# Hybrid transformer layer: RMSNorm, RWKV scan, sliding attention, merge, expert mixture

A Trainium2 kernel in Tile, and a series of changes to it. Each change is traced through the code, then its result is given.

The first block normalises `x` in four quarters of 512 tokens, transposes them on the tensor engine and stores each as an `F32R` pair (rounded part and remainder) in the tiles `hq[0]` to `hq[3]`. The loop over fourteen column blocks multiplies all four quarters by the RWKV weights, and in its early trips copies quarters to the DRAM tile `hT_d`. Later `dense()`, a generator advanced by `fill` between the steps of the scan, computes the attention and gate projections one quarter at a time, starting from `hk0` and reloading `hk[a]` from `hT_d` for the next quarter. Attention, the merge, the second norm and the experts follow. Tile dependencies, slots per tag and generated semaphores order the engines and the DMAs.

## The inputs

The reference program's inputs, by name, type and shape:

~~~text
x: float32 [1, 2048, 1024]
positions: int32 [1, 2048]
norm1_g: float32 [1, 1024]
w_in: float32 [1, 1024, 6144]
mu_prev: float32 [1, 1792]
mu_next: float32 [1, 1792]
w_decay0: float32 [1, 2, 512]
w_decay_up: float32 [1, 2, 64, 512]
a_gate0: float32 [1, 2, 512]
a_gate_up: float32 [1, 2, 64, 512]
g_up: float32 [1, 128, 512]
k_k: float32 [1, 512]
k_a: float32 [1, 512]
r_k: float32 [1, 8, 64]
gn_w: float32 [1, 512]
gn_b: float32 [1, 512]
w_rwkv_out: float32 [1, 512, 1024]
q_norm_g: float32 [1, 64]
k_norm_g: float32 [1, 64]
w_attn_out: float32 [1, 256, 1024]
b_merge: float32 [1, 2, 1024]
w_out: float32 [1, 1024, 1024]
norm2_g: float32 [1, 1024]
w_router_group: float32 [1, 1024, 4]
b_router_group: float32 [1, 4]
w_router_expert: float32 [1, 1024, 32]
b_router_expert: float32 [1, 32]
w_gate: float32 [1, 32, 1024, 512]
w_up: float32 [1, 32, 1024, 512]
w_down: float32 [1, 32, 512, 1024]
~~~

## The kernel

This version passes the check below. Parts that the changes do not touch are left out, as marked.

~~~python
import math
from contextlib import ExitStack
from itertools import chain
import concourse.bass as bass
import concourse.tile as tile
from concourse import mybir
from concourse._compat import with_exitstack
F32 = mybir.dt.float32
F32R = mybir.dt.float32r
I32 = mybir.dt.int32
U32 = mybir.dt.uint32
AF = mybir.ActivationFunctionType
OP = mybir.AluOpType
AX = mybir.AxisListType
PSUM = bass.MemoryType.PSUM
DRAM = bass.MemoryType.DRAM
T = 2048
D = 1024
KT = D // 128
NT = T // 128
H = 8
N = 64
HD = H * N
CH = 32
RC = 1792
AC = 2304
AH = 4
NE = 32
DE = 512
EPS = 1e-6
GN_EPS = 64e-5
CS = 11
FILL_PREP, FILL_FIRST, FILL_STEP, FILL_INV, FILL_LAST = 4, 6.5, (3.1, 3.1, 3.1), 6.5, 2.5
@with_exitstack
def hybrid_layer_kernel(ctx, tc, x, positions, norm1_g, w_in, mu_prev, mu_next, w_decay0, w_decay_up, a_gate0,
                        a_gate_up, g_up, k_k, k_a, r_k, gn_w, gn_b, w_rwkv_out, q_norm_g, k_norm_g, w_attn_out,
                        b_merge, w_out, norm2_g, w_router_group, b_router_group, w_router_expert, b_router_expert,
                        w_gate, w_up, w_down, out):
    nc = tc.nc
    V, S, G, PE = nc.vector, nc.scalar, nc.gpsimd, nc.tensor
    ctx.enter_context(nc.allow_low_precision("float32r parts of an exact float32 split"))
    counter = [0]
    def mk(pool, shape, dt, tag=None, **kw):
        counter[0] += 1
        return pool.tile(shape, dt, tag=tag or f"u{counter[0]}", name=f"{tag or 'u'}_{counter[0]}", **kw)
    def pool(name, bufs=1, space=None, stack=None, **kw):
        if space is not None:
            kw["space"] = space
        return (stack or ctx).enter_context(tc.tile_pool(name=name, bufs=bufs, **kw))
    dram = pool("dram", space=DRAM)
    def scratch(name, shape, dt=F32):
        return mk(dram, shape, dt, tag=name)
    xf = x.rearrange("b (i p) d -> (b i) p d", p=128)
    xq = x[0].rearrange("(q m j) d -> q j m d", q=4, j=4)
    winT = w_in[0].rearrange("(k p) c -> p k c", p=128)
    hT_d = scratch("hT_d", [4, 128, 4, 2, 2, 512], F32R)
    rkk_d = scratch("rkk_d", [12, 128, T])
    v_d = scratch("v_d", [T, HD])
    y_d = scratch("y_d", [2, T, HD])
    qkv_d = scratch("qkv_d", [3, T, 768])
    g_d = scratch("g_d", [16, 128, T])
    o_d = scratch("o_d", [3, T, 264])
    x2_d = out[0]
    h2_d = scratch("h2_d", [T + 1, D])
    inv_d = scratch("inv_d", [H, T])
    bon_d = scratch("bon_d", [2, H, T])
    cst = pool("cst")
    ident = mk(cst, [128, 128], F32, "ident")
    V.memset(ident, 1.0)
    G.affine_select(ident, ident, pattern=[[-1, 128]], compare_op=OP.is_equal, fill=0.0, base=0, channel_multiplier=1)
    stS = ctx.enter_context(ExitStack())
    sxp = pool("sxp", 1, None, stS, side="right")
    P = mk(sxp, [128, 72], F32, "prmT")
    DP = mk(sxp, [128, 64], F32, "drv")
    blk = mk(cst, [128, 2], F32, "blk")
    V.memset(blk, 0.0)
    V.memset(blk[0:64, 0:1], 1.0)
    V.memset(blk[64:128, 1:2], 1.0)
    def rsqrt(pl, y, v, shape, tag):
        t = mk(pl, shape, F32, tag)
        V.tensor_scalar(y.bitcast(I32), v.bitcast(I32), 1, None, op0=OP.logical_shift_right)
        V.tensor_scalar(y.bitcast(I32), y.bitcast(I32), -1, 0x5F3759DF, op0=OP.mult, op1=OP.add)
        for _ in range(3):
            V.tensor_tensor(t, y, y, op=OP.mult)
            V.scalar_tensor_tensor(t, t, -0.5, v, op0=OP.mult, op1=OP.mult)
            V.scalar_tensor_tensor(y, t, 1.5, y, op0=OP.add, op1=OP.mult)
    hp2 = pool("hp2", 1, None, stS, side="right")
    wp2 = pool("wp2", 1, None, stS, side="right")
    NRAW, NWH = 2, 5
    trig = mk(sxp, [128, 4, 4, 16], F32, "trig")
    sx = mk(sxp, [128, T], F32, "xwa")
    sg_d = scratch("sg_d", [128, T])
    def by_residue(ap):
        return ap.rearrange("p (j m) -> p j m", j=4)
    def natural(ap):
        return ap.rearrange("p (m j) -> p j m", j=4)
    def quarter(pl, tag, **kw):
        return [mk(pl, [128, 2, 2, 512], F32R, tag + (str(a) if not kw else ""), **kw) for a in range(4)]
    def columns(c, a):
        raw = mk(wp2, [128, KT // 2, 128], F32, "raw2", bufs=NRAW)
        (nc.sync if c % 2 else nc.scalar).dma_start(raw, winT[:, 4 * a:4 * a + 4, c * 128:(c + 1) * 128])
        wh = mk(wp2, [128, 2, KT // 2, 128], F32R, "wh2", bufs=NWH)
        S.activation(wh[:, 0], raw, AF.Copy)
        V.tensor_tensor(wh[:, 1], raw, wh[:, 0], op=OP.subtract)
        return wh
    def parameters(pl):
        prow = mk(pl, [72, 128], F32, "prow", bufs=1)
        r0 = 0
        for ap, n in ((mu_prev[0].rearrange("(c p) -> c p", p=128), 14),
                      (mu_next[0].rearrange("(c p) -> c p", p=128), 14),
                      (w_decay0[0].rearrange("d (c p) -> (d c) p", p=128), 8),
                      (a_gate0[0].rearrange("d (c p) -> (d c) p", p=128), 8),
                      (k_k[0].rearrange("(c p) -> c p", p=128), 4),
                      (k_a[0].rearrange("(c p) -> c p", p=128), 4),
                      (r_k[0].rearrange("(c e) n -> c (e n)", e=2), 4),
                      (b_merge[0].rearrange("e (c p) -> (e c) p", p=128), 16)):
            nc.sync.dma_start(prow[r0:r0 + n], ap)
            r0 += n
        pP = mk(ps1, [128, 72], F32, "tp")
        PE.transpose(pP, prow, ident[:72, :72])
        V.tensor_copy(P, pP)
        V.tensor_tensor(DP[:, 0:14], P[:, 0:14], P[:, 14:28], op=OP.add)
        V.tensor_scalar(DP[:, 0:14], DP[:, 0:14], -1.0, 1.0, op0=OP.mult, op1=OP.add)
        V.tensor_scalar(DP[:, 14:30], P[:, 28:44], 0.5, None, op0=OP.mult)
        V.tensor_scalar(DP[:, 30:34], P[:, 48:52], -0.5, 1.0, op0=OP.mult, op1=OP.add)
        V.tensor_scalar(DP[:, 34:38], P[:, 48:52], 0.5, None, op0=OP.mult)
        V.tensor_scalar(DP[:, 38:54], P[:, 56:72], 0.5, None, op0=OP.mult)
    first = []
    with ExitStack() as st:
        ps1 = pool("ps1", 2, PSUM, st)
        ps2 = pool("ps2", 2, PSUM, st)
        hp = pool("hT", 1, None, st)
        hq = [quarter(hp2, "hk", bufs=4) if q == 0 else quarter(hp, f"hq{q}") for q in range(3)]
        hk0 = hq[0]
        upu = pool("upu", 1, None, st)
        s0 = ExitStack()
        xa = pool("xa", 4, None, s0)
        with ExitStack() as s1:
            psj = pool("psj", 1, PSUM, s1)
            xp = pool("xp", 2, None, s1, side="right")
            g1 = mk(xp, [128, D], F32, "gb", bufs=1)
            grow = mk(xp, [1, D + 128], F32, "grow", bufs=1)
            nc.sync.dma_start(grow[:, 0:D], norm1_g[0:1, :])
            V.memset(grow[:, D:], 1.0)
            for f in range(2):
                pg = mk(ps1, [128, 512], F32, "tp")
                PE.matmul(pg, grow[:, D:], grow[:, f * 512:(f + 1) * 512], start=True, stop=True)
                V.tensor_copy(g1[:, f * 512:(f + 1) * 512], pg)
            for i2 in range(NT // 2):
                q, j0 = i2 // 2, i2 % 2 * 2
                if i2 == 6:
                    s0.close()
                    hq.append(quarter(pool("hT3", 1, None, st), "hq3"))
                if i2 == 1:
                    parameters(xp)
                if i2 in (2, 3):
                    first.append(columns(4, i2 - 2))
                xt = mk(xa if i2 < 6 else xp, [128, 2, D], F32, "xt")
                ss = mk(xp, [128, 2], F32, "ss")
                for j in range(2):
                    (nc.sync if j % 2 else nc.scalar).dma_start(xt[:, j], xq[q, j0 + j])
                for j in range(2):
                    junk = mk(psj, [128, D], F32, "jk")
                    S.activation(junk, xt[:, j], AF.Square, accum_out=ss[:, j:j + 1])
                V.tensor_scalar(ss, ss, 1.0 / D, EPS, op0=OP.mult, op1=OP.add)
                rs = mk(xp, [128, 2], F32, "rs")
                rsqrt(xp, rs, ss, [128, 2], "rq")
                for j in range(2):
                    V.scalar_tensor_tensor(xt[:, j], xt[:, j], rs[:, j:j + 1], g1, op0=OP.mult, op1=OP.mult)
                for k2 in range(KT // 2):
                    pt = mk(ps1, [128, 2, 256], F32, "tp")
                    for kk in range(2):
                        for j in range(2):
                            k = 2 * k2 + kk
                            PE.transpose(pt[:, kk, j * 128:(j + 1) * 128], xt[:, j, k * 128:(k + 1) * 128], ident)
                    hv = hq[q][k2][:, :, :, j0 * 128:j0 * 128 + 256]
                    S.activation(hv[:, :, 0], pt, AF.Copy)
                    V.tensor_tensor(hv[:, :, 1], pt, hv[:, :, 0], op=OP.subtract)
        with ExitStack() as s1:
            tp0 = pool("tp0", 1, None, s1, side="right")
            zr = mk(tp0, [1, D], F32, "zr")
            V.memset(zr, 0.0)
            nc.sync.dma_start(h2_d[T:T + 1], zr)
            posi = mk(tp0, [4, 512], I32, "posi")
            nc.sync.dma_start(posi, positions[0].rearrange("(q t) -> q t", q=4))
            posf = mk(tp0, [4, 512], F32, "posf")
            V.tensor_copy(posf, posi)
            posT = mk(tp0, [128, 4, 4], F32, "posT")
            pt = mk(ps1, [128, 4, 4], F32, "tp")
            for j in range(4):
                perm = mk(tp0, [4, 128], F32, "perm", bufs=2)
                V.tensor_copy(perm, posf[:, j::4])
                PE.transpose(pt[:, j], perm, ident[:4, :4])
            V.tensor_copy(posT.rearrange("p q j -> p j q"), pt)
            ang = mk(tp0, [128, 16, 8], F32, "ang")
            pv = posT.rearrange("p q j -> p (q j)")
            for f in range(8):
                V.tensor_scalar(ang[:, :, f], pv, 500000.0 ** (-f / 8.0), None, op0=OP.mult)
            kq = mk(tp0, [128, 16, 8], F32, "kq")
            V.tensor_scalar(kq, ang, 1.0 / (2.0 * math.pi), 12582912.0, op0=OP.mult, op1=OP.add)
            V.tensor_scalar(kq, kq, -12582912.0, None, op0=OP.add)
            for c in (6.28125, 1.93500518798828125e-3, 3.01991598196752e-7):
                V.scalar_tensor_tensor(ang, kq, -c, ang, op0=OP.mult, op1=OP.add)
            for lim, op in ((math.pi, OP.is_gt), (-math.pi, OP.is_lt)):
                V.tensor_scalar(kq, ang, lim, -2.0 * lim, op0=op, op1=OP.mult)
# ... lines 206 to 212 left out
        up = pool("up", 1, None, st, side="right")
        ssq = mk(ps1, [128, 512], F32, "ssq", bufs=1)
        def normalise(pr):
            for i4 in range(4):
                ts_ = slice(i4 * 512, (i4 + 1) * 512)
                kr = mk(up, [128, 512], F32, "vs", bufs=2)
                nc.sync.dma_start(kr, rkk_d[4 + pr, :, ts_])
                ib = mk(up, [128, 512], F32, "vs", bufs=2)
                for e in range(2):
                    nc.scalar.dma_start(ib[e * 64:(e + 1) * 64],
                                        inv_d[2 * pr + e:2 * pr + e + 1, ts_].to_broadcast([64, 512]))
                V.scalar_tensor_tensor(kr, ib, P[:, 44 + pr:45 + pr], kr, op0=OP.mult, op1=OP.mult)
                nc.sync.dma_start(rkk_d[8 + pr, :, ts_], kr)
        for n_, c in enumerate([4, 5, 6, 7, 12, 13, 0, 1, 2, 3, 8, 9, 10, 11]):
            whs = [columns(c, a) for a in range(2)] if n_ else first
            u = mk(upu, [128, T + 2], F32, "u", bufs=2)
            V.memset(u[:, 0:1], 0.0)
            V.memset(u[:, T + 1:T + 2], 0.0)
            for q in range(4):
                pp = mk(ps2, [128, 512], F32, "pp", bufs=3)
                n = 0
                for k in range(KT):
                    for a, b in ((0, 0), (0, 1), (1, 0)):
                        PE.matmul(pp, whs[k // 4][:, a, k % 4], hq[q][k // 2][:, k % 2, b], start=n == 0,
                                  stop=n == 3 * KT - 1)
                        n += 1
                S.activation(natural(u[:, 1 + q * 512:1 + (q + 1) * 512]), by_residue(pp), AF.Copy)
            dst = sx if c == 12 else mk(up, [128, T], F32, "m")
            S.activation(dst, u[:, 1:T + 1], AF.Copy, scale=DP[:, c:c + 1])
            V.scalar_tensor_tensor(dst, u[:, 0:T], P[:, c:c + 1], dst, op0=OP.mult, op1=OP.add)
            V.scalar_tensor_tensor(dst, u[:, 2:T + 2], P[:, 14 + c:15 + c], dst, op0=OP.mult, op1=OP.add)
            if c < 8:
                nc.sync.dma_start(rkk_d[c], dst)
            if 4 <= c < 8:
                pr = c - 4
                S.activation(u[:, 0:T], dst, AF.Square, scale=P[:, 44 + pr:45 + pr])
                for i in range(NT):
                    o = ssq[:, :128].rearrange("p (h i) -> p h i", h=H)[:, 2 * pr:2 * pr + 2, i]
                    PE.matmul(o, u[:, i * 128:(i + 1) * 128], blk, start=True, stop=True)
            elif 8 <= c < 12:
                for i4 in range(4):
                    pt = mk(ps1, [128, 512], F32, "tp")
                    for j in range(4):
                        i = i4 * 4 + j
                        PE.transpose(pt[:, j * 128:(j + 1) * 128], dst[:, i * 128:(i + 1) * 128], ident)
                    vs = mk(up, [128, 512], F32, "vs", bufs=2)
                    S.activation(vs, pt, AF.Copy)
                    nc.sync.dma_start(v_d.rearrange("(i p) f -> p i f", p=128)[:, i4 * 4:i4 * 4 + 4,
                                                                              (c - 8) * 128:(c - 7) * 128],
                                      vs.rearrange("p (i f) -> p i f", i=4))
            elif c == 12:
                S.activation(sx[0:64], sx[0:64], AF.Tanh)
            elif c == 13:
                S.activation(dst, dst, AF.Tanh, scale=0.5)
                V.tensor_scalar(dst, dst, 0.5, 0.5, op0=OP.mult, op1=OP.add)
                nc.sync.dma_start(sg_d, dst)
            if c == 7:
                sv = mk(up, [128, 128], F32, "sv")
                V.tensor_scalar(sv, ssq[:, :128], 1e-24, None, op0=OP.max)
                iv = mk(up, [128, 128], F32, "iv")
                rsqrt(up, iv, sv, [128, 128], "rk")
                pt = mk(ps1, [128, 512], F32, "tp")
                PE.transpose(pt[:, :128], iv, ident)
                ivT = mk(up, [128, 128], F32, "ivT")
                V.tensor_copy(ivT, pt[:, :128])
                nc.sync.dma_start(inv_d.rearrange("h (i p) -> (h i) p", p=128), ivT)
            if 1 <= n_ <= 4:
                for a in range(4):
                    G.dma_start(hT_d[n_ - 1, :, a], hq[n_ - 1][a])
            if 5 <= n_ <= 8:
                normalise(n_ - 5)
    NC = T // CH
    stB = ctx.enter_context(ExitStack())
    sc = pool("scan", 1, None, stB)
    wk = pool("wk", 1, None, stB)
    WC = mk(sc, [128, NC, H], F32, "WC")
    qrow = mk(wk, [40, 128], F32, "Zs")
    for d in range(2):
        ds_ = slice(d * 64, d * 64 + 64)
        nc.sync.dma_start(qrow[0:8, ds_], w_decay0[0, d].rearrange("(h n) -> h n", n=N))
        nc.sync.dma_start(qrow[8:16, ds_], a_gate0[0, d].rearrange("(h n) -> h n", n=N))
        nc.sync.dma_start(qrow[16:24, ds_], k_a[0].rearrange("(h n) -> h n", n=N))
        nc.sync.dma_start(qrow[24:32, ds_], k_a[0].rearrange("(h n) -> h n", n=N))
        nc.sync.dma_start(qrow[32:40, ds_], r_k[0])
    Q = mk(sc, [128, 40], F32, "Q")
    upw = mk(sc, [128, 2, HD], F32, "upw")
    nc.sync.dma_start(upw[0:64], w_decay_up[0].rearrange("d p c -> p d c"))
    nc.sync.dma_start(upw[64:128], a_gate_up[0].rearrange("d p c -> p d c"))
    msk = mk(sc, [128, 2, 64], F32, "msk")
    V.memset(msk, 1.0)
    for d in range(2):
        sg = -1 if d == 0 else 1
        for r in range(2):
            blk32 = msk[0:32, d, r * 32:(r + 1) * 32]
            G.affine_select(blk32, blk32, pattern=[[-sg, 32]], compare_op=OP.is_ge, fill=0.0, base=r - 1,
                            channel_multiplier=sg)
# ... lines 309 to 314 left out
    CDEC = -0.5 * math.exp(-0.5)
# ... lines 316 to 320 left out
    pq = mk(psA, [128, 512], F32, "pre", bufs=2)
    PE.transpose(pq[:, :40], qrow, ident[:40, :40])
    V.tensor_scalar(Q[:, 0:16], pq[:, 0:16], 0.5, None, op0=OP.mult)
    V.tensor_scalar(Q[:, 16:24], pq[:, 16:24], -0.5, 1.0, op0=OP.mult, op1=OP.add)
# ... lines 325 to 330 left out
    AR, BT, UV = {}, {}, {}
    MR = [mk(sc, [128, 3, 2, H, 64], F32, f"M{d}") for d in range(2)]
    rkk = rkk_d.rearrange("(w a) (e n) t -> n w a e t", w=3, e=2)
    fl = "p a b -> p (a b)"
    def load_v(i):
        uv = UV[i] = mk(sc, [128, 4, HD], F32, "uv", bufs=2)
        vc = v_d.rearrange("(c s) f -> c s f", s=CH)
        for j in range(4 * i, 4 * i + 4):
            for d, c in enumerate((j, NC - 1 - j)):
                p = c % 2 * 64
                nc.sync.dma_start(uv[p + 32:p + 64, j % 4], vc[c])
    def add_v(i, d):
        uv, M = UV[i], MR[d][:, i % 3]
        pa = mk(psA, [128, 2, H // 2, N], F32, "pre", bufs=2)
        for s in range(4):
            c = s if d == 0 else 3 - s
            for h in range(H):
                p, o = c % 2 * 64, c % 2 * 64 + h % 2 * 32
                PE.matmul(pa[o:o + 32, s // 2, h // 2], M[p + 32:p + 64, c // 2, h, 0:CH],
                          uv[p + 32:p + 64, s, h * N:(h + 1) * N], start=True, stop=True)
        for p in range(2):
            s = p if d == 0 else 1 - p
            for e in range(2):
                o = p * 64 + e * 32
                S.activation(uv[p * 64:p * 64 + 32, s::2].rearrange("p s (h e n) -> p s h e n", e=2, n=N)[:, :, :, e],
                             pa[o:o + 32], AF.Copy)
    def prep(i, hh):
        ti = (i, NT - 1 - i)
        tk = [slice(t * 128, (t + 1) * 128) for t in ti]
        ld = mk(wk, [128, 3, 4, 128], F32, "ld", bufs=1)
        for d in range(2):
            for w in range(3):
                nc.sync.dma_start(ld[d * 64:(d + 1) * 64, w].rearrange("n (a e) t -> n a e t", e=2),
                                  rkk[:, w, 2 * hh:2 * hh + 2, :, tk[d]])
        r, k, kk = (ld[:, w] for w in range(3))
        t = [mk(wk, [128, 4, 128], F32, f"t{m}") for m in range(2)]
        for m in range(2):
            z = mk(psA, [128, 4, 128], F32, "pre", bufs=2)
            for h4 in range(4):
                h = hh * 4 + h4
                for d in range(2):
                    PE.matmul(z[d * 64:(d + 1) * 64, h4], upw[m * 64:(m + 1) * 64, d, h * 64:(h + 1) * 64],
                              sx[m * 64:(m + 1) * 64, tk[d]], start=True, stop=True)
            for h4 in range(4):
                o = 8 * m + hh * 4 + h4
                S.activation(t[m][:, h4], z[:, h4], AF.Tanh, scale=0.5, bias=Q[:, o:o + 1])
            yield
        lw, ta = t
# ... lines 379 to 385 left out
        wi = mk(wk, [128, 4, 128], F32, "wi")
        S.activation(wi, lw, AF.Exp, scale=-1.0)
        S.activation(lw, lw, AF.Exp)
        hs = slice(hh * 4, hh * 4 + 4)
        S.activation(WC[0:64, 4 * i:4 * i + 4, hs].rearrange("p c h -> p h c"), cs[0:64, :, CH - 1::CH], AF.Exp)
        for c in range(4):
            j = 4 * i + 2 - c
            if j >= 0:
                S.activation(WC[64:128, j, hs], cs[64:128, :, c * CH + CH - 1], AF.Exp, scale=-1.0)
        yield
        kf = mk(wk, [128, 4, 128], F32, "cs")
        for h4 in range(4):
            h = hh * 4 + h4
            S.activation(kf[:, h4], ta[:, h4], AF.Identity, scale=Q[:, 24 + h:25 + h], bias=Q[:, 16 + h:17 + h])
        V.tensor_scalar(ta, ta, 1.0, -0.5, op0=OP.add, op1=OP.mult)
        V.tensor_tensor(kf, kf, k, op=OP.mult)
# ... lines 402 to 404 left out
        def q4(ap):
            return ap.rearrange("p a (c t) -> p a c t", t=CH)
        V.tensor_tensor(bk[:, :, :, CH:], q4(kf), q4(wi), op=OP.mult)
        G.tensor_tensor(kf, kf, r, op=OP.mult)
        G.tensor_tensor(ta, ta, kk, op=OP.mult)
        V.tensor_tensor(bk[:, :, :, :CH], q4(ta), q4(wi), op=OP.mult)
        V.tensor_tensor(ar[:, :, :, :CH], q4(kk), q4(wa), op=OP.mult)
        V.tensor_tensor(ar[:, :, :, CH:], q4(r), q4(lw), op=OP.mult)
        yield
        for cp in range(2):
            pt = mk(psA, [128, 4, 128], F32, "pre", bufs=2)
            for h4 in range(4):
                PE.transpose(pt[:, h4], bk[:, h4, 2 * cp:2 * cp + 2].rearrange("p c x -> p (c x)"), ident)
            S.activation(bt[:, cp], pt, AF.Copy)
        for d in range(2):
            yield
            pm = mk(psA, [128, 2, 4, 64], F32, "pre", bufs=2)
            for cp in range(2):
                for h4 in range(4):
                    for p in range(2):
                        c = 2 * cp + p
                        PE.matmul(pm[p * 64:(p + 1) * 64, cp, h4], bk[d * 64:(d + 1) * 64, h4, c],
                                  ar[d * 64:(d + 1) * 64, h4, c], start=True, stop=True)
            V.tensor_tensor(MR[d][:, i % 3, :, hs], pm, msk[:, d, None, None, :].to_broadcast([128, 2, 4, 64]),
                            op=OP.mult)
# ... lines 430 to 437 left out
    def invert(jj):
        X = mk(wk, [128, CH, CH], F32, "bk")
        views = []
        lo, hi = sorted(((2 * jj) % 3, (2 * jj + 1) % 3))
        for d in range(2):
            M = MR[d][:, lo:hi + 1:hi - lo].rearrange("p i c h x -> p i (c h) x")
# ... lines 444 to 450 left out
        L = mk(wk, [128, CH - CS, CH], F32, "ld", bufs=1)
# ... lines 452 to 471 left out
    def step(j, between):
# ... lines 473 to 477 left out
        ZY = mk(psA, [128, 512], F32, "ZY", bufs=2)
        cc = (j, NC - 1 - j)
        info = []
        for d, c in enumerate(cc):
            info.append((slice(d * 64, d * 64 + 64), d, c % 4, (c % 2) * 64, c // 2 % 2, MR[d][:, i % 3]))
        uv = UV[i][:, j % 4]
        for h in range(H if j else 0):
            o = slice(h * 64, h * 64 + 64)
            for ds_, d, c4, b, qc, M in info:
                PE.matmul(ZY[b:b + 64, o], AR[i, h // 4][ds_, h % 4, c4], St[ds_, h], start=h == 0, stop=False,
                          skip_group_check=True)
        Zs = mk(wk, [128, 512], F32, "Zs")
        if j:
# ... lines 491 to 495 left out
        for h in range(H):
            o = slice(h * 64, h * 64 + 64)
            for ds_, d, c4, b, qc, M in info:
                PE.matmul(Up[d][b + h % 2 * 32:b + h % 2 * 32 + 32, h // 2], M[b:b + 32, qc, h, 0:CH], Zs[b:b + 32, o],
                          start=True, stop=True)
        for ds_, d, c4, b, qc, M in info:
            uh = uv[b:b + 32].rearrange("p (h e n) -> p h e n", e=2, n=N)
            for e in range(2):
                if d == 0:
                    V.tensor_copy(uh[:, :, e], Up[d][b + e * 32:b + e * 32 + 32])
                else:
                    S.activation(uh[:, :, e], Up[d][b + e * 32:b + e * 32 + 32], AF.Copy)
        between(1)
        if not last:
            Sp = mk(psA, [128, H, 64], F32, "Sp")
            for h in range(H):
                o = slice(h * 64, h * 64 + 64)
                for ds_, d, c4, b, qc, M in info:
                    PE.matmul(Sp[ds_, h], BT[i, h // 4][b:b + 64, qc, h % 4, ds_], uv[b:b + 64, o], start=True,
                              stop=True)
            Sn = mk(sc, [128, H, 64], F32, "St", bufs=2)
            V.tensor_tensor(Sn, Sp, St, op=OP.add)
            St = Sn
        for h in range(H):
            o = slice(h * 64, h * 64 + 64)
            for ds_, d, c4, b, qc, M in info:
                PE.matmul(ZY[b + 32:b + 64, o], M[b:b + 64, qc, h, CH:], uv[b:b + 64, o], start=j + h == 0, stop=True,
                          skip_group_check=True)
        Ys = mk(wk, [128, 512], F32, "Ys")
        if j:
            S.activation(Ys, ZY, AF.Copy)
        for ds_, d, c4, b, *_ in info:
            if j == 0:
                S.activation(Ys[b + 32:b + 64], ZY[b + 32:b + 64], AF.Copy)
            nc.sync.dma_start(y_d[d, cc[d] * CH:(cc[d] + 1) * CH], Ys[b + 32:b + 64])
        between(2)
# ... lines 532 to 538 left out
    def store(g, q, w, qs):
        cs_ = slice(w * 256, w * 256 + 256)
        if g == 0:
            nc.sync.dma_start(qkv_d[0].rearrange("(q m j) f -> q m j f", q=4, j=4)[q, :, :, cs_], qs)
        elif g == 1:
            nc.sync.dma_start(qkv_d[1].rearrange("(j q m) f -> q m j f", q=4, j=4)[q, :, :, cs_], qs)
        else:
            v5 = qkv_d[2].rearrange("(e j q p) f -> q e p j f", q=4, e=4, j=4)
            for e in range(4):
                nc.sync.dma_start(v5[q, e, :, :, cs_], qs[e::4])
    def lhs(j, tl, k, part):
        return tl[k // 2][:, k % 2, part, 128 * j:128 * j + 128]
    def panel_piece(c0, a):
        raw = mk(wp2, [128, 2, 256], F32, "raw2", bufs=NRAW)
        nc.sync.dma_start(raw, winh[a, :, :, c0:c0 + 256])
        wh = mk(wp2, [128, 2, 2, 256], F32R, "wh2", bufs=NWH)
        S.activation(wh[:, 0], raw, AF.Copy)
        V.tensor_tensor(wh[:, 1], raw, wh[:, 0], op=OP.subtract)
        return wh
    def finish(g, q, w, qs):
        if w < 2:
            q16 = qs.rearrange("p j (h n) -> p (j h) n", n=N)
            sv = mk(ap, [128, 16], F32, "sv2")
            for i8 in (slice(0, 8), slice(8, 16)):
                sq = mk(ap, [128, 8, N], F32, "sq", bufs=1)
                S.activation(sq, q16[:, i8], AF.Square)
                V.tensor_reduce(sv[:, i8], sq, axis=AX.X, op=OP.add)
            V.tensor_scalar(sv, sv, 1.0 / N, EPS, op0=OP.mult, op1=OP.add)
            ri = mk(ap, [128, 16], F32, "ri")
            rsqrt(ap, ri, sv, [128, 16], "rt")
            V.tensor_tensor(q16, q16, ri[:, :, None].to_broadcast([128, 16, N]), op=OP.mult)
            V.tensor_tensor(q16, q16, gq[:, w, None, :].to_broadcast([128, 16, N]), op=OP.mult)
# ... lines 571 to 577 left out
            V.tensor_tensor(m[:, 3], t1, si, op=OP.mult)
            V.tensor_tensor(t1, m[:, 0], m[:, 1], op=OP.subtract)
            V.tensor_tensor(t2, m[:, 2], m[:, 3], op=OP.add)
        store(g, q, w, qs)
    PASS = ((0, 0), (0, 1), (1, 0))
    def dense():
        todo = [(q, g, w, RC + w * 768 + g * 256) for q in range(4) for g in range(3) for w in range(3)]
        todo += [(q, 3, c, RC + AC + c * 256) for q in range(4) for c in range(8)]
        todo.sort(key=lambda t: t[0])
        hk = list(hk0)
        wt = [panel_piece(todo[0][3], a) for a in range(4)]
        for n, (q, g, w, c0) in enumerate(todo):
# ... lines 590 to 593 left out
            qs = mk(ap, [128, 4, 256], F32, "qs", bufs=2) if g < 3 else None
            order = ([(e, k) for k2 in range(4) for e in range(2) for k in (2 * k2, 2 * k2 + 1)] if piecewise else
                     [(e, k) for e in range(2) for k in range(KT)])
            pp = {}
            for u, (e, k) in enumerate(order):
                wk_ = wt[k // 2][:, :, k % 2]
                if e not in pp:
                    pp[e] = mk(psD, [128, 512], F32, "dn")
                if g < 3:
                    for j in range(2):
                        for m, (a, b) in enumerate(PASS):
                            PE.matmul(pp[e][:, j * 256:(j + 1) * 256], lhs(2 * e + j, hk, k, a), wk_[:, b],
                                      start=k + j + m == 0, stop=k + j + m == KT + 2, skip_group_check=True)
                else:
                    for m, (a, b) in enumerate(PASS):
                        PE.matmul(pp[e], wk_[:, a, e * 128:e * 128 + 128], hk[k // 2][:, k % 2, b],
                                  start=k + m == 0, stop=k + m == KT + 1)
                if k == KT - 1:
                    if g < 3:
                        S.activation(qs[:, 2 * e:2 * e + 2], pp[e].rearrange("p (j c) -> p j c", j=2), AF.Copy)
                        if e:
                            finish(g, q, w, qs)
                    else:
                        gs = mk(ap, [128, 512], F32, "gs", bufs=1)
                        ct = 2 * w + e
                        S.activation(natural(gs), by_residue(pp[e]), AF.Tanh, scale=0.5, bias=DP[:, 38 + ct:39 + ct])
                        nc.sync.dma_start(g_d[ct, :, q * 512:(q + 1) * 512], gs)
                if last and u % 4 == 3 and q < 3:
                    a = u // 4
                    hk[a] = mk(hp2, [128, 2, 2, 512], F32R, "hk", bufs=4)
                    nc.sync.dma_start(hk[a].bitcast(F32), hT_d[q + 1, :, a].bitcast(F32))
                if u in free and n + 1 < len(todo):
                    nxt.append(panel_piece(todo[n + 1][3], free[u]))
                yield
            wt = nxt
    dn = dense()
    owed = [0]
    def fill(n):
        owed[0] += n
        while owed[0] >= 1:
            owed[0] -= 1
            next(dn, None)
    def mixed(gens, n):
        for g in gens:
            for _ in g:
                fill(n)
            fill(n)
    load_v(0)
    load_v(1)
    mixed([prep(0, 0), prep(0, 1), prep(1, 0), prep(1, 1)], FILL_PREP)
    for d in range(2):
        add_v(0, d)
    mixed([invert(0)], FILL_FIRST)
    for jj in range(T // 256):
        more = jj < T // 256 - 1
        i2 = 2 * jj + 2
        for s in range(8):
            if s % 4 == 0:
                side = chain(prep(i2 + s // 4, 0), prep(i2 + s // 4, 1)) if more else iter(())
            def between(n):
                next(side, None)
                fill(FILL_STEP[n] if more else FILL_LAST)
# ... lines 656 to 658 left out
            if s in (5, 6) and more:
                add_v(i2, s - 5)
            if s % 4 == 3:
                for _ in side:
                    pass
                if more:
                    load_v(i2 + s // 4)
        if more:
            mixed([invert(jj + 1)], FILL_INV)
# ... lines 668 to 671 left out
    REST = [32 if s == 0 else 0 if s % 2 == 0 else 64 if s < 8 else 32 for s in range(NE)]
    CAP = 128 + max(REST)
    NB = 32
    rt = pool("route", 1)
    OVS = mk(rt, [128, 2, NT], F32, "OVS")
    IDX1 = mk(rt, [128, NE], I32, "IDX1")
    IDX2 = mk(rt, [64, NE], I32, "IDX2")
    RK = mk(rt, [128, 2, NT], F32, "RK")
    EID = mk(rt, [128, 2, NT], F32, "EID")
# ... lines 681 to 687 left out
    TOK = mk(rt, [128, NT], F32, "TOK")
    TW = mk(rt, [128, 2, NT, 2], F32, "TW")
    BE = mk(rt, [1, NB], I32, "BE")
    NOV = mk(rt, [1, 1], I32, "NOV")
    EOF = mk(rt, [1, NE], I32, "EOF")
    rnk = mk(rt, [2 * NE, 1], F32, "rnk")
    io = mk(rt, [128, CAP], F32, "io")
    G.iota(io, pattern=[[1, CAP]], base=0, channel_multiplier=0, allow_small_or_imprecise_dtypes=True)
    G.iota(TOK, pattern=[[128, NT]], base=0, channel_multiplier=1, allow_small_or_imprecise_dtypes=True)
    tri = mk(rt, [128, 128], F32, "tri")
    V.memset(tri, 1.0)
# ... lines 699 to 711 left out
    for m in range(2):
        V.tensor_copy(idn2[m * NE:(m + 1) * NE], ident[m * NE:(m + 1) * NE, m * NE:(m + 1) * NE])
    low = mk(rt, [2 * NE, NE], F32, "low")
    V.tensor_scalar(low, io[0:2 * NE, 0:NE], -1.0, None, op0=OP.mult)
# ... lines 716 to 731 left out
    for g in (2, 1, 0):
# ... lines 733 to 736 left out
        for i0 in range(0, NT, nb):
            first, end = (max(i0 - 1, 0), min(i0 + nb + 1, NT)) if g == 0 else (i0, i0 + nb)
            QK = mk(at, [128, 4, 512], F32, "QK", bufs=2)
            for i in range(first, end):
                raw = mk(at, [128, 512], F32, "qkr", bufs=3)
                nc.sync.dma_start(raw, qkv_d[g, i * 128:(i + 1) * 128, 0:512])
                own = 0 if i0 <= i < i0 + nb else 2
                pt = mk(psC, [128, 4, 128], F32, "tq")
                for c in range(own, 4):
                    PE.transpose(pt[:, c], raw[:, c * 128:(c + 1) * 128], ident)
                S.activation(QK[:, own:, (i - first) * 128:(i - first + 1) * 128], pt[:, own:], AF.Copy)
            for i in range(i0, i0 + nb):
                lo = i // n_sub * n_sub
                hi = lo + n_sub
                m = 1 if i == lo else 2 if i == hi - 1 else 0
                li = i - first
                own = slice(li * 128, li * 128 + 128)
                bA, bC = 2 * li - (i > lo), 2 * li + 1 + (i < hi - 1)
                v0 = mk(at, [128, 256], F32, "v0", bufs=4)
                nc.sync.dma_start(v0, vs[i])
                if g < 2:
                    v1 = mk(at, [128, 256], F32, "v1", bufs=4)
                    nc.sync.dma_start(v1[0:64], vs[i - 1, 64:128] if i else vs[0, 0:64])
                    nc.sync.dma_start(v1[64:128], vs[min(i + 1, NT - 1), 0:64])
                sm = mk(at, [128, 2, 2, 256], F32, "sm", bufs=3)
                for e in range(2):
# ... lines 763 to 813 left out
    def split_T(dst, src, nk, ps, tag):
        for k in range(nk):
            pt = mk(ps, [128, 256], F32, tag)
            for j in range(2):
                PE.transpose(pt[:, j * 128:(j + 1) * 128], src[:, j, k * 128:(k + 1) * 128], ident)
            S.activation(dst[:, k, 0], pt, AF.Copy)
            V.tensor_tensor(dst[:, k, 1], pt, dst[:, k, 0], op=OP.subtract)
# ... lines 821 to 863 left out
    YT, OT = {}, {}
    for _ in rwkv(0, psC, "tq"):
        pass
    def weights(name, ap, kt):
        res = []
        for k in range(kt):
            raw = mk(at, [128, D], F32, "wst")
            nc.sync.dma_start(raw, ap[k * 128:(k + 1) * 128])
            wh = mk(w5, [128, 2, D], F32R, f"{name}{k}")
            S.activation(wh[:, 0], raw, AF.Copy)
            V.tensor_tensor(wh[:, 1], raw, wh[:, 0], op=OP.subtract)
            res.append(wh)
        return res
# ... lines 877 to 882 left out
    def onehot(val, n, tag):
        mx = mk(y5, [128, 2], F32, tag + "m")
        V.tensor_reduce(mx, val, axis=AX.X, op=OP.max)
        oh = mk(y5, [128, 2, n], F32, tag + "o")
        V.tensor_tensor(oh, val, mx[:, :, None].to_broadcast([128, 2, n]), op=OP.is_equal)
        V.tensor_tensor(oh, oh, desc[:, None, 0:n].to_broadcast([128, 2, n]), op=OP.mult)
        m2 = mk(y5, [128, 2], F32, tag + "x")
        V.tensor_reduce(m2, oh, axis=AX.X, op=OP.max)
        V.tensor_tensor(oh, oh, m2[:, :, None].to_broadcast([128, 2, n]), op=OP.is_equal)
        return mx, oh
    def route(q, LG):
# ... lines 894 to 919 left out
        OH = mk(y5, [128, 3, 2, 4, 8], F32, "OH")
# ... lines 921 to 940 left out
        for k in range(2):
            OW = mk(y5, [128, 2, 2, NE], F32, "OW")
# ... lines 943 to 995 left out
    def residual(xr, mT, f):
        fs = slice(f * 512, f * 512 + 512)
        px = mk(psE, [128, 512], F32, "px")
        n = 0
        for k in range(KT):
            for a, b in PASS:
                PE.matmul(px, mT[:, k, a], wO[k][:, b, fs], start=n == 0, stop=n == 3 * KT - 1)
                n += 1
        V.scalar_tensor_tensor(xr[:, fs], px, 0.5, xr[:, fs], op0=OP.mult, op1=OP.add)
    def norm2(i, xr):
        nc.sync.dma_start(x2_d[i * 128:(i + 1) * 128], xr)
        h2 = mk(y5, [128, D], F32, "h2")
        s2 = mk(y5, [128, 1], F32, "s2")
        S.activation(h2, xr, AF.Square, accum_out=s2)
        V.tensor_scalar(s2, s2, 1.0 / D, EPS, op0=OP.mult, op1=OP.add)
        r2 = mk(y5, [128, 1], F32, "r2")
        rsqrt(y5, r2, s2, [128, 1], "rt2")
        V.scalar_tensor_tensor(h2, xr, r2, g2, op0=OP.mult, op1=OP.mult)
        nc.sync.dma_start(h2_d[i * 128:(i + 1) * 128], h2)
        return h2
# ... lines 1016 to 1030 left out
    def tail(q, LG, h2):
        yield from logits(h2, LG[:, 1])
        yield
        yield from route(q, LG)
# ... lines 1035 to 1037 left out
    for q in range(8):
# ... lines 1039 to 1044 left out
        LG = mk(y5, [128, 2, 36], F32, "LG", bufs=2)
# ... lines 1046 to 1097 left out
    def expert(e):
        return slice(e, e + 1) if isinstance(e, int) else bass.ds(e, 1)
    def piece(wsrc, e, a, kt, c, eng=V):
        raw = mk(rw, [128, kt, c], F32, "raw")
        nc.sync.dma_start(raw, wsrc[0, expert(e)].rearrange("o (a k p) c -> a p (o k) c", a=2, p=128)[a])
        wh = mk(sw, [128, 2, kt, c], F32R, "wh")
        for k in range(0, kt, kt // 2):
            ks = slice(k, k + kt // 2)
            S.activation(wh[:, 0, ks], raw[:, ks], AF.Copy)
            eng.tensor_tensor(wh[:, 1, ks], raw[:, ks], wh[:, 0, ks], op=OP.subtract)
        return raw, wh
    def load_gu(e, eng=V):
        return [piece(w, e, a, 4, 512, eng) for a in range(2) for w in (w_gate, w_up)]
    def load_dn(e):
        return [piece(w_down, e, a, 2, 1024) for a in range(2)]
    wgu = load_gu(0, G)
    def overflow_list():
# ... lines 1115 to 1148 left out
        CP = mk(xw, [128, 2, NT], F32, "CP")
# ... lines 1150 to 1159 left out
    def add_rows(src, idx):
        G.indirect_dma_start(out=x2_d, out_offset=bass.IndirectOffsetOnAxis(ap=idx, axis=0), in_=src, in_offset=None,
                             bounds_check=T - 1, oob_is_err=False, compute_op=OP.add)
    def overflow(j, pl, pp):
        pi = mk(pp, [128, 2], F32, "tx", bufs=2)
        for i in range(NT):
            for k in range(2):
                rr = mk(pl, [128, 128], F32, "orr", bufs=3)
                V.tensor_scalar(rr, io[:, 0:128], j[:, k, i:i + 1], None, op0=OP.is_equal)
                PE.matmul(pi, rr, TW[:, k, i], start=i + k == 0, stop=i + k == NT)
        ix = mk(pl, [128, 1], I32, "oix")
        V.tensor_scalar(ix, pi[:, 0:1], float(T), None, op0=OP.add)
        wv = mk(pl, [128, 1], F32, "owv")
        V.tensor_copy(wv, pi[:, 1:2])
        return ix, wv
# ... lines 1175 to 1177 left out
        def rows(ix, n, tag):
            xg = mk(xw, [n, D], F32, tag, bufs=2)
            G.indirect_dma_start(out=xg, out_offset=None, in_=h2_d,
                                 in_offset=bass.IndirectOffsetOnAxis(ap=ix, axis=0))
            return xg
        def gather(e):
            n = REST[e]
            return rows(IDX1[:, e:e + 1], 128, "xg"), rows(IDX2[0:n, e:e + 1], n, "xg2") if n else None
        def turn(xg):
            xT = mk(xw, [128, 2, KT, 128], F32R, "xT")
            for a in range(2):
                pt = mk(psX, [128, 4, 128], F32, "tx", bufs=2)
                for k in range(4):
                    PE.transpose(pt[:, k], xg[:, (4 * a + k) * 128:(4 * a + k + 1) * 128], ident)
                S.activation(xT[:, 0, 4 * a:4 * a + 4], pt, AF.Copy)
                V.tensor_tensor(xT[:, 1, 4 * a:4 * a + 4], pt, xT[:, 0, 4 * a:4 * a + 4], op=OP.subtract)
            return xT
        def turn2(xg2):
            n = xg2.shape[0]
            pt = mk(psX, [128, KT, n], F32, "tx", bufs=2)
            for k in range(KT):
                PE.transpose(pt[:, k], xg2[:, k * 128:(k + 1) * 128], ident[:n, :n])
            xT2 = mk(xw, [128, KT, n], F32, "xT2", bufs=2)
            S.activation(xT2, pt, AF.Copy)
            return xT2
# ... lines 1203 to 1286 left out
            def between():
                nonlocal xT2
                if e < NE - 1 and REST[e + 1]:
                    xT2 = turn2(gn[1])
# ... lines 1291 to 1353 left out
_INS = ['x', 'positions', 'norm1_g', 'w_in', 'mu_prev', 'mu_next', 'w_decay0', 'w_decay_up', 'a_gate0', 'a_gate_up',
# ... lines 1355 to 1357 left out
_OUTS = [((1, 2048, 1024), 'float32')]
def kernel(**inputs):
# ... lines 1360 to 1366 left out
    for name in _INS:
        a = _np.ascontiguousarray(inputs[name])
        arrays[f"in_{name}_dram"] = a
        args.append(nc.dram_tensor(f"in_{name}_dram", a.shape, _mybir.dt.from_np(a.dtype), kind="ExternalInput").ap())
    for i, (shape, dtype) in enumerate(_OUTS):
        dt = _mybir.dt.from_np(_np.dtype(dtype))
        args.append(nc.dram_tensor(f"out_{i}_dram", shape, dt, kind="ExternalOutput").ap())
# ... lines 1374 to 1378 left out
~~~

## The check

Each version is built for the chip and then run in the instruction-level simulator with its race detector on. The run must end, and the outputs must be finite and agree with the reference within bounds. A version can fail by a data race (a PSUM bank conflict among them), a semaphore race, a deadlock, NaN or inf, wrong values, a read of memory that it has not written, or a refusal by the build. The simulator fills memory that was never written with NaN and refuses most reads of bytes that still belong to an earlier tile. Tile gives a tile its slot at its first write; tiles of one tag take their slots in the order in which the code first writes them, while other ready work may be reordered; a deadlock over slots is found when the kernel is built.

## Change 1, to the kernel above

~~~diff
--- before.py
+++ after.py
@@ -276,9 +276,9 @@
                 ivT = mk(up, [128, 128], F32, "ivT")
                 V.tensor_copy(ivT, pt[:, :128])
                 nc.sync.dma_start(inv_d.rearrange("h (i p) -> (h i) p", p=128), ivT)
-            if 1 <= n_ <= 4:
+            if 2 <= n_ <= 4:
                 for a in range(4):
-                    G.dma_start(hT_d[n_ - 1, :, a], hq[n_ - 1][a])
+                    nc.sync.dma_start(hT_d[n_ - 2, :, a].bitcast(F32), hq[n_ - 1][a].bitcast(F32))
             if 5 <= n_ <= 8:
                 normalise(n_ - 5)
     NC = T // CH
@@ -621,7 +621,7 @@
                 if last and u % 4 == 3 and q < 3:
                     a = u // 4
                     hk[a] = mk(hp2, [128, 2, 2, 512], F32R, "hk", bufs=4)
-                    nc.sync.dma_start(hk[a].bitcast(F32), hT_d[q + 1, :, a].bitcast(F32))
+                    nc.sync.dma_start(hk[a].bitcast(F32), hT_d[q, :, a].bitcast(F32))
                 if u in free and n + 1 < len(todo):
                     nxt.append(panel_piece(todo[n + 1][3], free[u]))
                 yield
~~~

The change spills only `hq[1]` to `hq[3]`, into `hT_d` slots 0 to 2, through `nc.sync` with both sides viewed as `F32`, and makes `dense()` reload from `hT_d[q]`. Two things are to be checked: whether the slot `hT_d[q]` holds quarter `q + 1` at each reload of `hk[a]`, and whether `hk0` still holds quarter 0 when `dense()` starts without a spilled copy.

Under `if 2 <= n_ <= 4:` the spill runs for `n_` = 2, 3 and 4 and writes `hq[1]`, `hq[2]` and `hq[3]` into slots `n_ - 2` = 0, 1 and 2, four tiles `a` each. The reload stands under `q < 3`, so it reads slots 0, 1 and 2 while the panels of quarters 0, 1 and 2 end. Slot `q` thus holds quarter `q + 1`, which `todo`, sorted by `q`, processes next. Each reload depends on the spill of the same `hT_d` bytes, so a semaphore orders them. With both sides viewed as `F32` the copy involves no cast; the Trainium skill's page "DMA: Bandwidth & Descriptors" leaves casts, which include every float32r destination, to GpSimd.

`hk0` is `hq[0]`, made by `quarter(hp2, "hk", bufs=4)`: four tiles on four slots. `hp2` is opened on `stS`, so the end of the `st` block does not free it. `hk = list(hk0)` reads those tiles directly, and a reloaded `hk[a]` gets a slot only after all readers of the old tile. Quarter 0 needs no copy in DRAM.

Verdict: it passes the check.

Result: the version passed the check.

## Change 2, to the kernel above

~~~diff
--- before.py
+++ after.py
@@ -621,7 +621,7 @@
                 if last and u % 4 == 3 and q < 3:
                     a = u // 4
                     hk[a] = mk(hp2, [128, 2, 2, 512], F32R, "hk", bufs=4)
-                    nc.sync.dma_start(hk[a].bitcast(F32), hT_d[q + 1, :, a].bitcast(F32))
+                    nc.sync.dma_start(hk[a].bitcast(F32), hT_d[q, :, a].bitcast(F32))
                 if u in free and n + 1 < len(todo):
                     nxt.append(panel_piece(todo[n + 1][3], free[u]))
                 yield
~~~

The change makes the reload of `hk[a]` in `dense()` read `hT_d[q]` in place of `hT_d[q + 1]`, and leaves the spill into `hT_d[n_ - 1]` as it is. Two things are to be checked: whether each `hT_d` slot read by `dense()` has been written by the spill, and whether `hT_d[q]` holds the quarter that the matmuls of `q + 1` need.

The spill runs under `if 1 <= n_ <= 4:` and writes `hq[n_ - 1]` into `hT_d[n_ - 1]`, so slots 0 to 3 receive quarters 0 to 3, each with all four `a`. The reload, limited by `q < 3`, reads slots 0, 1 and 2. Every byte it reads has been written, and dependency tracking on `hT_d` puts the reload after the spill. No NaN enters here.

The reload runs while the panels of quarter `q` end, and its tiles serve the matmuls of quarter `q + 1`. At `q` = 0 it fetches slot 0, which is quarter 0 again; at `q` = 1 it fetches quarter 1, and at `q` = 2 quarter 2. The panels of quarters 1, 2 and 3 therefore multiply the normalised tokens of quarters 0, 1 and 2.

`store(g, q, w, qs)` still writes to the rows of quarter `q` in `qkv_d`, and the gates go to `g_d[ct, :, q * 512:(q + 1) * 512]`. Tokens 512 to 2047 get queries, keys, values and gates projected from the tokens 512 places earlier, so the outputs are finite and wrong.

Verdict: it gives wrong values.

Result: the version gave wrong values.

~~~text
output 0 (1, 2048, 1024): relative error 7.745e-01 (under 2e-2 is asked for); farthest at (0, 1935, 340): 3.6413216590881348 for -23.994718551635742
~~~

## Change 3, on top of change 1

~~~diff
--- before.py
+++ after.py
@@ -138,44 +138,42 @@
         with ExitStack() as s1:
             psj = pool("psj", 1, PSUM, s1)
             xp = pool("xp", 2, None, s1, side="right")
-            g1 = mk(xp, [128, D], F32, "gb", bufs=1)
-            grow = mk(xp, [1, D + 128], F32, "grow", bufs=1)
-            nc.sync.dma_start(grow[:, 0:D], norm1_g[0:1, :])
-            V.memset(grow[:, D:], 1.0)
-            for f in range(2):
-                pg = mk(ps1, [128, 512], F32, "tp")
-                PE.matmul(pg, grow[:, D:], grow[:, f * 512:(f + 1) * 512], start=True, stop=True)
-                V.tensor_copy(g1[:, f * 512:(f + 1) * 512], pg)
-            for i2 in range(NT // 2):
-                q, j0 = i2 // 2, i2 % 2 * 2
-                if i2 == 6:
+            grow = mk(xp, [KT, 128], F32, "grow", bufs=1)
+            nc.sync.dma_start(grow, norm1_g[0].rearrange("(k p) -> k p", p=128))
+            pg = mk(ps1, [128, KT], F32, "tp")
+            PE.transpose(pg, grow, ident[:KT, :KT])
+            g1 = mk(xp, [128, KT], F32, "gb", bufs=1)
+            V.tensor_copy(g1, pg)
+            for q in range(4):
+                if q == 3:
                     s0.close()
                     hq.append(quarter(pool("hT3", 1, None, st), "hq3"))
-                if i2 == 1:
+                ss = mk(xp, [128, 4], F32, "ss")
+                xs = []
+                for j in range(4):
+                    if j % 2 == 0:
+                        xt = mk(xa if q < 3 else xp, [128, 2, D], F32, "xt")
+                    xs.append(xt[:, j % 2])
+                    (nc.sync if j % 2 else nc.scalar).dma_start(xs[j], xq[q, j])
+                if q == 0:
                     parameters(xp)
-                if i2 in (2, 3):
-                    first.append(columns(4, i2 - 2))
-                xt = mk(xa if i2 < 6 else xp, [128, 2, D], F32, "xt")
-                ss = mk(xp, [128, 2], F32, "ss")
-                for j in range(2):
-                    (nc.sync if j % 2 else nc.scalar).dma_start(xt[:, j], xq[q, j0 + j])
-                for j in range(2):
+                else:
+                    first += [columns(4, a) for a in range(2)] if q == 1 else []
+                for j in range(4):
                     junk = mk(psj, [128, D], F32, "jk")
-                    S.activation(junk, xt[:, j], AF.Square, accum_out=ss[:, j:j + 1])
+                    S.activation(junk, xs[j], AF.Square, accum_out=ss[:, j:j + 1])
                 V.tensor_scalar(ss, ss, 1.0 / D, EPS, op0=OP.mult, op1=OP.add)
-                rs = mk(xp, [128, 2], F32, "rs")
-                rsqrt(xp, rs, ss, [128, 2], "rq")
-                for j in range(2):
-                    V.scalar_tensor_tensor(xt[:, j], xt[:, j], rs[:, j:j + 1], g1, op0=OP.mult, op1=OP.mult)
-                for k2 in range(KT // 2):
-                    pt = mk(ps1, [128, 2, 256], F32, "tp")
-                    for kk in range(2):
-                        for j in range(2):
-                            k = 2 * k2 + kk
-                            PE.transpose(pt[:, kk, j * 128:(j + 1) * 128], xt[:, j, k * 128:(k + 1) * 128], ident)
-                    hv = hq[q][k2][:, :, :, j0 * 128:j0 * 128 + 256]
-                    S.activation(hv[:, :, 0], pt, AF.Copy)
-                    V.tensor_tensor(hv[:, :, 1], pt, hv[:, :, 0], op=OP.subtract)
+                rs = mk(xp, [128, 4], F32, "rs")
+                rsqrt(xp, rs, ss, [128, 4], "rq")
+                for j in range(4):
+                    (G if j % 2 else V).tensor_scalar(xs[j], xs[j], rs[:, j:j + 1], None, op0=OP.mult)
+                for k in range(KT):
+                    pt = mk(ps1, [128, 512], F32, "tp")
+                    for j in range(4):
+                        PE.transpose(pt[:, j * 128:(j + 1) * 128], xs[j][:, k * 128:(k + 1) * 128], ident)
+                    hv = hq[q][k // 2][:, k % 2]
+                    S.activation(hv[:, 0], pt, AF.Copy, scale=g1[:, k:k + 1])
+                    V.scalar_tensor_tensor(hv[:, 1], pt, g1[:, k:k + 1], hv[:, 0], op0=OP.mult, op1=OP.subtract)
         with ExitStack() as s1:
             tp0 = pool("tp0", 1, None, s1, side="right")
             zr = mk(tp0, [1, D], F32, "zr")
@@ -621,7 +619,7 @@
                 if last and u % 4 == 3 and q < 3:
                     a = u // 4
                     hk[a] = mk(hp2, [128, 2, 2, 512], F32R, "hk", bufs=4)
-                    nc.sync.dma_start(hk[a].bitcast(F32), hT_d[q, :, a].bitcast(F32))
+                    nc.sync.dma_start(hk[a].bitcast(F32), hT_d[q + 1, :, a].bitcast(F32))
                 if u in free and n + 1 < len(todo):
                     nxt.append(panel_piece(todo[n + 1][3], free[u]))
                 yield
~~~

The change rewrites the first normalisation to work on whole quarters, applies `g1` per partition after the transposes, and makes `dense()` reload `hk[a]` from `hT_d[q + 1]`. Two things are to be checked: whether both parts of `hv` carry the gain `g1[:, k:k + 1]` of their own columns, and whether every slot `hT_d[q + 1]` has been written with quarter `q + 1`.

`grow` holds `norm1_g` as `(k p) -> k p`, and its transpose gives `g1[p, k]` = gain of channel 128k + p. After the four transposes of step `k`, partition p of `pt` is that same channel. `S.activation(..., scale=g1[:, k:k + 1])` writes the rounded product to `hv[:, 0]`, and `V.scalar_tensor_tensor` forms `pt` times the same gain minus `hv[:, 0]`. Both parts carry the right gain.

The spill is that of the version it starts from: `n_` = 2, 3, 4 puts `hq[1]`, `hq[2]`, `hq[3]` into slots 0, 1, 2 of the four in `hT_d`. The reload now reads `hT_d[q + 1]`: slot 1 at `q` = 0, slot 2 at `q` = 1, slot 3 at `q` = 2. The spill's range ends at slot 2, so the last reload copies a slice of `hT_d` that consists wholly of the NaN fill.

The first two reloads are also wrong, since slots 1 and 2 hold quarters 2 and 3 where 1 and 2 are needed. Those values are finite and would show only in the final comparison, whereas the read of slot 3 is caught as it happens.

Verdict: it produces NaN or inf.

Result: the version produced NaN or inf.

~~~text
NonfiniteError: hT_d_1_57 has 262144 nan elements, 100%
~~~

## Change 4, on top of change 1

~~~diff
--- before.py
+++ after.py
@@ -53,7 +53,7 @@
     xf = x.rearrange("b (i p) d -> (b i) p d", p=128)
     xq = x[0].rearrange("(q m j) d -> q j m d", q=4, j=4)
     winT = w_in[0].rearrange("(k p) c -> p k c", p=128)
-    hT_d = scratch("hT_d", [4, 128, 4, 2, 2, 512], F32R)
+    hT_d = scratch("hT_d", [3, 128, 4, 2, 2, 512], F32R)
     rkk_d = scratch("rkk_d", [12, 128, T])
     v_d = scratch("v_d", [T, HD])
     y_d = scratch("y_d", [2, T, HD])
@@ -138,44 +138,42 @@
         with ExitStack() as s1:
             psj = pool("psj", 1, PSUM, s1)
             xp = pool("xp", 2, None, s1, side="right")
-            g1 = mk(xp, [128, D], F32, "gb", bufs=1)
-            grow = mk(xp, [1, D + 128], F32, "grow", bufs=1)
-            nc.sync.dma_start(grow[:, 0:D], norm1_g[0:1, :])
-            V.memset(grow[:, D:], 1.0)
-            for f in range(2):
-                pg = mk(ps1, [128, 512], F32, "tp")
-                PE.matmul(pg, grow[:, D:], grow[:, f * 512:(f + 1) * 512], start=True, stop=True)
-                V.tensor_copy(g1[:, f * 512:(f + 1) * 512], pg)
-            for i2 in range(NT // 2):
-                q, j0 = i2 // 2, i2 % 2 * 2
-                if i2 == 6:
+            grow = mk(xp, [KT, 128], F32, "grow", bufs=1)
+            nc.sync.dma_start(grow, norm1_g[0].rearrange("(k p) -> k p", p=128))
+            pg = mk(ps1, [128, KT], F32, "tp")
+            PE.transpose(pg, grow, ident[:KT, :KT])
+            g1 = mk(xp, [128, KT], F32, "gb", bufs=1)
+            V.tensor_copy(g1, pg)
+            for q in range(4):
+                if q == 3:
                     s0.close()
                     hq.append(quarter(pool("hT3", 1, None, st), "hq3"))
-                if i2 == 1:
+                ss = mk(xp, [128, 4], F32, "ss")
+                xs = []
+                for j in range(4):
+                    if j % 2 == 0:
+                        xt = mk(xa if q < 3 else xp, [128, 2, D], F32, "xt")
+                    xs.append(xt[:, j % 2])
+                    (nc.sync if j % 2 else nc.scalar).dma_start(xs[j], xq[q, j])
+                if q == 0:
                     parameters(xp)
-                if i2 in (2, 3):
-                    first.append(columns(4, i2 - 2))
-                xt = mk(xa if i2 < 6 else xp, [128, 2, D], F32, "xt")
-                ss = mk(xp, [128, 2], F32, "ss")
-                for j in range(2):
-                    (nc.sync if j % 2 else nc.scalar).dma_start(xt[:, j], xq[q, j0 + j])
-                for j in range(2):
+                else:
+                    first += [columns(4, a) for a in range(2)] if q == 1 else []
+                for j in range(4):
                     junk = mk(psj, [128, D], F32, "jk")
-                    S.activation(junk, xt[:, j], AF.Square, accum_out=ss[:, j:j + 1])
+                    S.activation(junk, xs[j], AF.Square, accum_out=ss[:, j:j + 1])
                 V.tensor_scalar(ss, ss, 1.0 / D, EPS, op0=OP.mult, op1=OP.add)
-                rs = mk(xp, [128, 2], F32, "rs")
-                rsqrt(xp, rs, ss, [128, 2], "rq")
-                for j in range(2):
-                    V.scalar_tensor_tensor(xt[:, j], xt[:, j], rs[:, j:j + 1], g1, op0=OP.mult, op1=OP.mult)
-                for k2 in range(KT // 2):
-                    pt = mk(ps1, [128, 2, 256], F32, "tp")
-                    for kk in range(2):
-                        for j in range(2):
-                            k = 2 * k2 + kk
-                            PE.transpose(pt[:, kk, j * 128:(j + 1) * 128], xt[:, j, k * 128:(k + 1) * 128], ident)
-                    hv = hq[q][k2][:, :, :, j0 * 128:j0 * 128 + 256]
-                    S.activation(hv[:, :, 0], pt, AF.Copy)
-                    V.tensor_tensor(hv[:, :, 1], pt, hv[:, :, 0], op=OP.subtract)
+                rs = mk(xp, [128, 4], F32, "rs")
+                rsqrt(xp, rs, ss, [128, 4], "rq")
+                for j in range(4):
+                    (G if j % 2 else V).tensor_scalar(xs[j], xs[j], rs[:, j:j + 1], None, op0=OP.mult)
+                for k in range(KT):
+                    pt = mk(ps1, [128, 512], F32, "tp")
+                    for j in range(4):
+                        PE.transpose(pt[:, j * 128:(j + 1) * 128], xs[j][:, k * 128:(k + 1) * 128], ident)
+                    hv = hq[q][k // 2][:, k % 2]
+                    S.activation(hv[:, 0], pt, AF.Copy, scale=g1[:, k:k + 1])
+                    V.scalar_tensor_tensor(hv[:, 1], pt, g1[:, k:k + 1], hv[:, 0], op0=OP.mult, op1=OP.subtract)
         with ExitStack() as s1:
             tp0 = pool("tp0", 1, None, s1, side="right")
             zr = mk(tp0, [1, D], F32, "zr")
~~~

The change shrinks `hT_d` to three slots and rewrites the first normalisation to work on whole quarters, with `g1` applied per partition after the transposes. Two things are to be checked: whether the spill and the reload of `hT_d` stay within three slots and agree on the quarter in each, and whether the `xt` slots of `xa` and `xp` suffice for the two tiles that `xs` keeps live.

The spill writes slots `n_ - 2` for `n_` = 2, 3, 4, which are 0, 1 and 2, from `hq[1]`, `hq[2]` and `hq[3]`. The reload reads `hT_d[q]` for `q` = 0, 1, 2. All indices lie inside the new first dimension of 3, and slot `q` holds quarter `q + 1`, which the next panels use.

A quarter makes `xt` at `j` = 0 and `j` = 2: two tiles. `xa` has 4 slots, so quarters 0 and 1 fill them, and quarter 2 waits for the tiles of quarter 0. Their last readers are the 32 transposes of quarter 0, which stand earlier and need nothing from quarter 2. Quarter 3 takes its two tiles from `xp`, which has 2 slots. No wait closes on itself.

The gain also holds: `g1[p, k]` is the gain of channel 128k + p, the channel on partition p of `pt` in step `k`. `hv[:, 0]` is the rounded product and `hv[:, 1]` the same product minus it. Residue `j` still lands in columns `j * 128` onward, as `by_residue` expects.

Verdict: it passes the check.

Result: the version passed the check.

## Change 5, on top of change 4

~~~diff
--- before.py
+++ after.py
@@ -53,7 +53,7 @@
     xf = x.rearrange("b (i p) d -> (b i) p d", p=128)
     xq = x[0].rearrange("(q m j) d -> q j m d", q=4, j=4)
     winT = w_in[0].rearrange("(k p) c -> p k c", p=128)
-    hT_d = scratch("hT_d", [3, 128, 4, 2, 2, 512], F32R)
+    hT_d = scratch("hT_d", [4, 128, 4, 2, 2, 512], F32R)
     rkk_d = scratch("rkk_d", [12, 128, T])
     v_d = scratch("v_d", [T, HD])
     y_d = scratch("y_d", [2, T, HD])
@@ -274,9 +274,9 @@
                 ivT = mk(up, [128, 128], F32, "ivT")
                 V.tensor_copy(ivT, pt[:, :128])
                 nc.sync.dma_start(inv_d.rearrange("h (i p) -> (h i) p", p=128), ivT)
-            if 2 <= n_ <= 4:
+            if 1 <= n_ <= 4:
                 for a in range(4):
-                    nc.sync.dma_start(hT_d[n_ - 2, :, a].bitcast(F32), hq[n_ - 1][a].bitcast(F32))
+                    G.dma_start(hT_d[n_ - 1, :, a], hq[n_ - 1][a])
             if 5 <= n_ <= 8:
                 normalise(n_ - 5)
     NC = T // CH
@@ -619,7 +619,7 @@
                 if last and u % 4 == 3 and q < 3:
                     a = u // 4
                     hk[a] = mk(hp2, [128, 2, 2, 512], F32R, "hk", bufs=4)
-                    nc.sync.dma_start(hk[a].bitcast(F32), hT_d[q, :, a].bitcast(F32))
+                    nc.sync.dma_start(hk[a].bitcast(F32), hT_d[q + 1, :, a].bitcast(F32))
                 if u in free and n + 1 < len(todo):
                     nxt.append(panel_piece(todo[n + 1][3], free[u]))
                 yield
~~~

The change gives `hT_d` four slots, spills `hq[0]` to `hq[3]` into them with `G.dma_start` and no bitcast, and reloads `hk[a]` from `hT_d[q + 1]`. Two things are to be checked: whether `hT_d[q + 1]` holds quarter `q + 1` at each reload, and whether the `F32R` transfer from the `G` queue preserves both parts of the split that the `F32` reload expects.

`hT_d` is declared with a first dimension of 4, and `if 1 <= n_ <= 4:` writes `hq[0]` to `hq[3]` into slots `n_ - 1` = 0 to 3, for each of the four `a`. The reload at `q` = 0, 1, 2 reads slots 1, 2, 3, which hold quarters 1, 2, 3, the ones the next panels multiply. Slot 0 is written and not reloaded, because `hk = list(hk0)` serves quarter 0 from `hp2`. The tracked write of `hT_d` makes each reload wait for the completion semaphore of its spill.

Both sides of the spill are `F32R`. The Trainium skill's page "DMA: Bandwidth & Descriptors" states that a float32r source is read as float32, that a float32r destination therefore casts, and that casts belong to GpSimd; `G.dma_start` is that queue. The values were already rounded when `S.activation` wrote `hv[:, 0]` and `V.scalar_tensor_tensor` wrote `hv[:, 1]` into `F32R` tiles, so rounding them again changes nothing. The reload on `nc.sync` views both sides as `F32`, a plain copy without a cast, and both parts return intact.

Verdict: it passes the check.

Result: the version passed the check.
